# A change to a kernel

A Trainium2 kernel in raw Bass. Each change is traced through the code before it is run; then its result is given, and at the end why.

## The inputs

From the reference program:

~~~python
D_MODEL = 1024
BATCH = 1
SEQ = 512
DEPTH = 2
A_HEADS = 4
A_HEAD_DIM = 64
A_WIDTH = A_HEADS * 2 * A_HEAD_DIM
Q_BLOCK = 128
B_WIDTH = 512
B_GROUPS = 4
B_GROUP_DIM = B_WIDTH // B_GROUPS
B_CHUNK = 128
C_HEADS = 8
C_HEAD_DIM = 64
C_WIDTH = C_HEADS * C_HEAD_DIM
C_PATTERNS = ((128, 1), (512, 4), (2048, 16))
C_BLOCK = 128
N_BRANCH = 3
BRANCH_WIDTH = 512
IN_COLS = 4 * A_WIDTH + 3 * B_WIDTH + 4 * C_WIDTH + N_BRANCH * D_MODEL
ROPE_THETA = 500000.0
ROPE_FRAC = 4
EPS = 1e-6
HEAD_DIM = 64
GROUP_HEADS = 4
GROUP_WIDTH = GROUP_HEADS * HEAD_DIM
N_GROUPS = 4
MIX_WIDTH = N_GROUPS * GROUP_WIDTH
BLOCK = 128
NEG_INF = -1e30
FOX_H = GROUP_HEADS
FOX_BIAS_INIT = 3.0
MLA_H = GROUP_HEADS
MLA_Q_RANK = D_MODEL // 4
MLA_KV_RANK = D_MODEL // 8
MLA_NOPE = HEAD_DIM
MLA_ROPE = HEAD_DIM // 2
MLA_V = HEAD_DIM
ROPE_THETA_2 = 10000.0
SB_H = GROUP_HEADS
SWA_H = GROUP_HEADS
SWA_KV_H = 2
WINDOW = 128
D_FF = ((8 * D_MODEL + 767) // 768) * 256
ALPHA = (2.0 * DEPTH) ** 0.25
def setup_inputs(seed=0):
    out = dict(first_inputs(seed))
    for name, value in second_inputs(seed + 1).items():
        if name != "x":
            out[name + "_2"] = value
    return out
def setup_inputs(seed=0):
    import zlib
    import numpy as np
    out = dict(_drawn_inputs(seed))
    spreads = {}
    factors = {'lam_k1': 2.705,
     'lam_q2': 2.928,
     'subln_g': 3.949,
     'sgu_ln_g': 7.19,
     'sgu_ln_b': 8.0,
     'fox_b_f_2': 64.0,
     'mla_g_q_2': 8.0,
     'mla_g_kv_2': 7.242,
     'swa_sinks_2': 7.216,
     'mix_g_2': 5.257}
    for name, (base, spread) in spreads.items():
        noise = np.random.default_rng([zlib.crc32(name.encode()), seed]).standard_normal(out[name].shape)
        drawn = base * np.exp(spread * noise) if base else spread * noise
        out[name] = __import__('jax').numpy.asarray(drawn.astype(out[name].dtype))
    for name, factor in factors.items():
        out[name] = (out[name] * factor).astype(out[name].dtype)
    return out
~~~

## The kernel

This version passes the check below. Parts that the changes do not touch are left out, as marked.

~~~python
import math
from contextlib import ExitStack
import concourse.bass as bass
from concourse import mybir
F32 = mybir.dt.float32
F32R = mybir.dt.float32r
I32 = mybir.dt.int32
ALU = mybir.AluOpType
ACT = mybir.ActivationFunctionType
AX = mybir.AxisListType
DEPTH = 2
SEQ = 512
D = 1024
P = 128
NB = SEQ // P
# ... lines 16 to 23 left out
HD = 64
# ... lines 25 to 33 left out
B2_PACKED = (("wq0",), ("wk",), ("wv",), ("cq0",), ("cq1",), ("wq1",), ("ckv",), ("kr",), ("uq0", "uqr", "uk0", "uv0"), ("sq0",),
# ... lines 35 to 49 left out
C_INV = C_SEL + 4 * P
C_KEEP = C_INV + 8
M_CAUSAL, M_STRICT = 0, P
M_MULT = 2 * P
M_WIDTH = M_MULT + SEQ
P1_NORM, P1_SUBLN, P1_LAM, P1_INIT, P1_KEEP = 0, 8, 9, 9 + 4 * HD, 10 + 4 * HD
P1_COLS = 11 + 4 * HD
P2_GQ, P2_GKV, P2_MIX, P2_BF, P2_SINK = 0, 2, 3, 11, 12
P2_GIN, P2_BIN, P2_G1, P2_B1 = 16, 24, 32, 40
P2_COLS = 48
COLS = max(P1_COLS, P2_COLS)
ROWP = 2048
class Steps:
    def __init__(self, eng, sem):
        self.eng, self.sem, self.n = eng, sem, 0
    def __call__(self, ins):
        ins.then_inc(self.sem, 1)
        self.n += 1
        return self.n
    def wait(self, value=None):
        self.eng.wait_ge(self.sem, self.n if value is None else value)
TOTAL1 = {"unit_done": B1_UNITS, "tile_out0": 20 + 3 * KD, "tile_out1": 20 + 3 * KD, "tok_ready": 3 * (NB - 1), "tok_out": 2 * NB,
          "r_ready": 16, "r_out": 16, "rot_loaded0": 64 * N_ATT, "rot_loaded1": 64 * N_ATT, "qk_ready": 2 * N_ATT, "qk_placed": 96 * N_ATT,
          "scores_ready": 64, "max_ready": 64, "probs_ready": 64, "probs_normed": 32, "t_ready": 48, "t_out": 48,
          "pv_done": 32, "o_out": N_ATT, "sq_ready": N_A, "rs_ready": N_A, "z_ready": 4 + N_ATT, "v_ready": NB,
# ... lines 75 to 81 stand in the diff
          "latent_ready": 3, "gu_ready": 22}
class Counts:
    def __init__(self, names, stage):
        self.names, self.ones, self.twos = names, min(stage, DEPTH), max(stage - DEPTH, 0)
    def __call__(self, sem, value):
        name = self.names.get(sem.num, "")
        return self.ones * TOTAL1.get(name, 0) + self.twos * TOTAL2.get(name, 0) + value
def program(nc, x_in, pos_in, const_in, mask_in, swa_in, rope2_in, col_in, w_in, row1_in,
            row2_in, out):
    ctx = ExitStack()
    with ctx:
        base = nc.sbuf_base
        top = [(base + 31) // 32 * 32]
        addr = {}
        def sb(name, shape, dt=F32, at=None):
            size = 4
            for s in shape[1:]:
                size *= s
            offset = top[0] if at is None else at
            addr[name] = offset
            if at is None:
                top[0] += (size + 31) // 32 * 32
            return nc.alloc_sbuf_tensor_at(name, shape, dt, offset=offset)
        names = {}
# ... lines 106 to 143 left out
        rope_b = sb("rope_b", [P, SEQ])
# ... lines 145 to 173 left out
        k_lo = [[sb(f"k_lo{2 * i + m}", [P, SEQ], F32R, at=at) for m, at in enumerate(pair)]
                for i, pair in enumerate(((addr["ks0"], addr["ks1"]), (addr["rope_b"], addr["const"] + 4 * C_SEL)))]
        q_lo = sb("q_lo", [P, SEQ], F32R, at=addr["qs0"])
        sq_tmp = rope_b
        sq_hi = sb("sq_hi", [P, SEQ], F32R, at=addr["rope_b"])
# ... lines 179 to 205 left out
        small_done = sem("small_done")
        unit_done = sem("unit_done")
        tile_out = [sem(f"tile_out{b}") for b in range(2)]
        tok_ready = sem("tok_ready")
        tok_out = sem("tok_out")
# ... lines 211 to 223 left out
        r_ready = sem("r_ready")
        r_out = sem("r_out")
        rot_loaded = [sem(f"rot_loaded{i}") for i in range(2)]
        rot_cleared = sem("rot_cleared")
        qk_ready = sem("qk_ready")
# ... lines 229 to 256 left out
        gate_in = sem("gate_in")
        key_placed = sem("key_placed")
        rope_split = sem("rope_split")
# ... lines 260 to 277 left out
        KR_AT = B2_RING.index(("kr",))
        KR_UNITS = [first_unit(DEPTH + layer) + KR_AT for layer in range(DEPTH)]
        EXCHANGED = {B2_WO + 3: B2_WO + 4, B2_WO + 4: B2_WO + 3}
        def stored_at(n):
# ... lines 282 to 284 left out
            n += EXCHANGED.get(unit, unit) - unit
# ... lines 286 to 303 left out
        def block_of(h, half, tb):
            return h[:, 4 * half:4 * half + 4, tb * P:(tb + 1) * P]
        def by_k(bank):
            return bank[:, :].rearrange("p (k t) -> p k t", t=P)
        def normed(e, tb, half):
            return (NB + 1) * e + tb + 1 + (half if tb == NB - 1 else 0) - 1 if e else tb + 1
        def place(e, tb, half):
            return 2 * NB * e + (2 * tb + half if e else NB * half + tb) + 1
        def entry_transpose(pe, e, tb, src, halves=(0, 1)):
# ... lines 313 to 318 left out
            for half in halves:
                if half and e and tb == NB - 1:
                    pe.wait_ge(norm_in, normed(e, tb, 1))
                for k in range(4):
                    last = nc.tensor.transpose(entry_banks(e, tb)[half][:, k * P:(k + 1) * P],
                                               src[:, (4 * half + k) * P:(4 * half + k + 1) * P], ident)
                last.then_inc(xt_ready, 1)
        def entry_hi(act, e, tb, halves=(0, 1)):
            for half in halves:
                act.wait_ge(xt_ready, place(e, tb, half))
                nc.scalar.activation(block_of(h_hi, half, tb), by_k(entry_banks(e, tb)[half]), ACT.Copy).then_inc(xt_hi, 1)
        def entry_lo(dve, e, tb, halves=(0, 1)):
            for half in halves:
                dve.wait_ge(xt_hi, place(e, tb, half))
                nc.vector.tensor_tensor(block_of(h_lo, half, tb), by_k(entry_banks(e, tb)[half]),
                                        block_of(h_hi, half, tb).bitcast(F32), ALU.subtract).then_inc(xt_lo, 1)
# ... lines 335 to 365 left out
        def tile_part(pe, n, b, before, ks, kt=KD, mov=None, at=0, done=unit_done):
# ... lines 367 to 406 left out
        def tok_unit(pe, n0, j, units, kts, st_hi, st_lo, before, banks=TOK):
            split_wait(pe, n0 + j)
            for tb in range(NB):
                if j == 0 and before:
                    pe.wait_ge(tok_out, before - NB + tb + 1)
                last = tok_block(n0 + j, j, tb, kts, st_hi, st_lo, banks)
                if j == units - 1 and tb < NB - 1:
                    last.then_inc(tok_ready, 1)
# ... lines 415 to 419 left out
        def tok_group_by_block(pe, n0, units, kts, st_hi, st_lo, before, operand, after, banks=TOK):
# ... lines 421 to 425 left out
        def tok_rest_by_block(pe, n0, units, kts, st_hi, st_lo, after, banks=TOK):
            for tb in range(NB):
# ... lines 428 to 433 left out
                if tb < NB - 1:
                    last.then_inc(tok_ready, 1)
                after(tb)
        def tok_wait(dve, before, tb, n_end):
            if tb < NB - 1:
                dve.wait_ge(tok_ready, before + tb + 1)
# ... lines 440 to 485 left out
        def masked_max(bank, mask, to, low):
            return nc.vector.tensor_tensor_reduce(out=to, in0=bank, in1=mask, scale=-1.0, scalar=3.0e38,
# ... lines 488 to 492 left out
        SWA, MLA, SB, FOX = range(4)
        KIND = (SWA, SWA, MLA, MLA, SB, SB, FOX, FOX)
        SOFTMAX = {0: 0, 1: 1, 2: 2, 3: 3, 6: 4, 7: 5}
        SB0 = KIND.index(SB)
# ... lines 497 to 501 left out
        PARTS, ENDS = {}, {}
        queue = [(name, k) for name in B2_TILES[3:] for k in range(B2_KT.get(name, KD))]
        for step in range(STEPS):
            for half in range(2):
                PARTS[step, half], queue = queue[:QUOTA[step][half]], queue[QUOTA[step][half]:]
                ENDS[step, half] = [name for name, k in PARTS[step, half] if k == B2_KT.get(name, KD) - 1]
        assert not queue
        TILE = {name: t for t, name in enumerate(B2_TILES)}
        WHERE = {}
        DONE = {}
        for n, unit in enumerate(B2_RING):
            at = 0
            for name in unit:
                WHERE[name] = (n, at)
                at += B2_KT.get(name, KD)
                before = sum(signal is small_done for signal, _ in DONE.values())
                DONE[name] = (unit_done, n + 1) if name == unit[-1] else (small_done, before + 1)
        PREFIX = {SWA: "w", MLA: "u", SB: "s", FOX: "f"}
        LATE = {0: "wv", 2: "cq", 4: "ckv", 7: "uv0", 10: "uv1", 11: "e1", 14: "sv0", 18: "sv1", 19: "e3",
                22: "fv0", 27: "e5", 28: "fv1"}
        R2 = {name: i for i, name in enumerate([LATE[step] for step in sorted(LATE)] + ["e7"])}
        ROTATE2 = {5: "kr", 6: "qr"}
        GATE_STEP = 13
        rot2 = {"kr": rope_b, "qr": nrm}
        STACK = 3 * 32
# ... lines 527 to 533 stand in the diff
        assert len(R1) == TOTAL1["r_out"] and len(R2) == TOTAL2["r_out"]
        assert sum(signal is small_done for signal, _ in DONE.values()) == TOTAL2["small_done"]
        vw_t = ext[3][:, :].rearrange("p (b c) -> p b c", c=P)
        DEST = {"wq0": wq_t[0], "wq1": wq_t[1], "wk": wk_t, "ckv": ckv_t, "cq0": cq_t[0], "cq1": cq_t[1],
                "kr": raw_t[0], "uqr": raw_t[1], "uq0": qs[0], "uq1": qs[1], "uk0": ks[0], "uk1": ks[1],
                "sq0": wq_t[0], "sq1": cq_t[0], "sk0": wk_t, "sk1": ckv_t,
                "fq0": qs[0], "fq1": qs[1], "fk0": ks[0], "fk1": ks[1],
                "wv": raw_t[1], "uv0": raw_t[0], "uv1": raw_t[1], "sv0": raw_t[0], "sv1": raw_t[1],
                "fv0": raw_t[0], "fv1": raw_t[1]}
        def q_name(a):
            return f"{PREFIX[KIND[a]]}q{a % 2}"
        def k_name(a):
            return "wk" if KIND[a] == SWA else f"{PREFIX[KIND[a]]}k{a % 2}"
        def v_name(a):
            return "wv" if KIND[a] == SWA else f"{PREFIX[KIND[a]]}v{a % 2}"
        def v_of(a):
            return vw_t if KIND[a] == SWA else vs[a % 2]
        def head_of(a, m):
            i = a % 2
            return i + 2 * m if KIND[a] == SWA else 2 * i + m
        def first_key(a, qb):
            return max(0, qb - 1) * P if KIND[a] == SWA else 0
        def u_of(a, qb, m):
            return 8 * SOFTMAX[a] + 2 * qb + m
        def w_of(a, j):
            return 8 * (a - SB0) + 2 * j
        def banks(a, qb):
            if KIND[a] == SB:
                return (S, T)[qb % 2]
            return PT if a == N_ATT - 1 and qb % 2 == 0 else S
        def probs_at(a, qb):
            return sz if KIND[a] == FOX and qb % 2 else prob
# ... lines 566 to 573 left out
        assert not any(PARTS[step, half] for step in range(TAIL, STEPS) for half in range(2))
        OUT_FILL = {TAIL + 2: 0, TAIL + 3: 1}
        OUT_AT = (ext[0], ext[1], ext[0], ext[1], ext[0], ext[1], ext[3], rope_a)
        def step_before(a, qb, steps=1):
            return divmod(NB * a + qb - steps, NB) if NB * a + qb >= steps else None
        def is_sb(step):
            return step >= 0 and KIND[step // NB] == SB
        mla_scale = (HD + HD // 2) ** -0.5
        def sync_program(sp):
# ... lines 583 to 588 left out
                    gates = stored_at(n) - KR_AT + GATES_AT
                    for unit, cols in ((stored_at(n), slice(32, P)), (gates, slice(0, 32))):
                        sp.dma_start(raw[:, :, cols], w_in[unit, :, :].rearrange("p (k c) -> p k c", c=P)[:, :, cols]) \
                          .then_inc(raw_loaded[r % RAW], 16)
                    return
                sp.dma_start(raw_w[r % RAW][:, :], w_in[stored_at(n), :, :]).then_inc(raw_loaded[r % RAW], 16)
            def load_extra(e, freed):
                sp.wait_ge(unit_done, freed)
                for i in range(2):
                    n = FIRST_OF[e] + i
                    sp.dma_start(raw_of(n), w_in[stored_at(n), :, :]).then_inc(extra_loaded[i], 16)
            sp.dma_start(const[:, 0:2 * P], const_in[:, 0:2 * P]).then_inc(ident_loaded, 16)
            sp.dma_start(colp[:, :], col_in[0, :, :]).then_inc(cols_loaded, 16)
            for tb in range(NB):
                sp.dma_start(x[:, tb, :], x_in[tb * P:(tb + 1) * P, :]).then_inc(x_loaded[tb], 16)
                if tb < 2:
                    load(tb)
            load(2)
            load(3)
            sp.dma_start(cos[:, :].bitcast(I32), pos_in.partition_broadcast(P)).then_inc(pos_loaded, 16)
            sp.dma_start(const[:, C_INV:C_KEEP], const_in[:, C_INV:C_KEEP]).then_inc(inv_loaded, 16)
            sp.dma_start(const[:, 2 * P:C_SEL], const_in[:, 2 * P:C_SEL]).then_inc(params_loaded, 16)
            sp.dma_start(rowp[:, :], row1_in[0, :, :]).then_inc(rows_loaded, 16)
            sp.dma_start(causal[:, SEQ - P:SEQ], mask_in[:, M_CAUSAL:M_CAUSAL + P]).then_inc(masks_loaded, 16)
# ... lines 613 to 621 stand in the diff
                    for which, tile in enumerate("qk"):
                        if head_unit(tile, f) == n:
                            sp.wait_ge(tile_out[n % 2], at(tile_out[n % 2], before1(n) + 1))
                            exchange(rot_t[which], raw_t[which], which, HD, 8)
            def place1(at, n):
                for f in range(N_ATT):
                    for which, tile in enumerate("qk"):
                        if head_unit(tile, f) == n:
                            sp.wait_ge(qk_ready, at(qk_ready, 2 * f + which + 1))
                            for m in range(2):
                                own, other = slice(HD * m, HD * m + HD), slice(HD * (1 - m), HD * (2 - m))
                                dst = (k_two if which else q_two)[f % 2][m]
                                src = dst if which else q_lo
                                sp.dma_start(dst[other, :].bitcast(F32), src[own, :].bitcast(F32)).then_inc(qk_placed, 16)
                                if which:
                                    lo = k_lo[f % 2][m]
                                    sp.dma_start(lo[other, :].bitcast(F32), lo[own, :].bitcast(F32)).then_inc(qk_placed, 16)
            def exchange2(at, n):
                for which, (name, tile) in enumerate((("kr", "kr"), ("qr", "uqr"))):
                    if WHERE[tile][0] == n:
                        t = TILE[tile]
                        sp.wait_ge(tile_out[t % 2], at(tile_out[t % 2], t // 2 + 1))
                        exchange(rot2[name], raw_t[which], which, 32, 16, 0 if which else 32)
                        if which:
                            sp.wait_ge(qk_ready, at(qk_ready, 1))
                            sp.dma_start(z_t[0:32, :], z_t[32:64, :]).then_inc(key_placed, 16)
            def place2(at, n):
                for i in range(2):
                    if WHERE["uqr"][0] + 1 + i == n:
                        sp.wait_ge(rope_split, at(rope_split, 2))
                        if i == 0:
                            sp.dma_start(kr_two[0:32, :].bitcast(F32), kr_two[32:64, :].bitcast(F32)).then_inc(stack_placed[0], 16)
                        for m in range(2):
                            j = 2 * m + i
                            for to, of in ((0, qr_hi), (32, qr_lo), (64, qr_hi)):
                                sp.dma_start(qr_two[j][to:to + 32, :].bitcast(F32), of[32 * j:32 * j + 32, :].bitcast(F32)) \
                                  .then_inc(stack_placed[i], 16)
            for stage in range(2 * DEPTH):
                layer, n0 = stage % DEPTH, first_unit(stage)
                at = Counts(names, stage)
                for n in range(n0 if stage else RAW, first_unit(stage + 1)):
# ... lines 663 to 686 left out
                    elif n == n0 + B2_FFN + 2 and stage + 1 < 2 * DEPTH:
                        sp.dma_start(colp[:, :], col_in[stage + 1, :, :]).then_inc(cols_loaded, 16)
                    elif n == n0 + B2_WO + 4:
                        load_extra(ENTRY_FF[layer], n0 + B2_WO + 2)
                    elif n == first_unit(stage + 1) - 4 and stage + 1 < 2 * DEPTH:
                        load_extra(ENTRY2[layer + 1], n0 + B2_PART[1])
                    elif n == n0 + B2_FFN + 6:
# ... lines 694 to 730 left out
        def tensor_block1(pe, layer):
            at, n0, e = Counts(names, layer), layer * B1_UNITS, ENTRY1[layer]
            def v_block(j, tb):
# ... lines 734 to 739 left out
                elif j == NB - 1:
                    last.then_inc(tok_ready, 1)
# ... lines 742 to 782 left out
            def mix(g):
                pe.wait_ge(vb_ready, at(vb_ready, 2 * NB))
                if g:
                    pe.wait_ge(r_out, at(r_out, g))
# ... lines 787 to 789 left out
                last.then_inc(r_ready, 1)
            def tile1(n, half):
                tile_part(pe, n0 + n, n % 2, at(tile_out[n % 2], before1(n)), range(4 * half, 4 * half + 4))
            for g in range(4):
                for j in range(2):
                    for half in range(2):
                        tile1(B1_UZ + 2 * g + j, half)
                if g:
                    mix(g - 1)
            def v_transpose(f):
                n = head_unit("v", f)
                pe.wait_ge(tile_out[n % 2], at(tile_out[n % 2], before1(n) + 1))
                pe.wait_ge(r_out, at(r_out, R1["v", f]))
                for b in range(NB):
                    last = nc.tensor.transpose(R[:, b * P:(b + 1) * P], raw_t[0][:, b * P:(b + 1) * P], ident)
                last.then_inc(r_ready, 1)
            def sum_squares(a):
                pe.wait_ge(sq_ready, at(sq_ready, a + 1))
                pe.wait_ge(r_out, at(r_out, R1["sum", a]))
                nc.tensor.matmul(R[:, :], ones_r[:, :], act_hi[:, 9, :], start=True, stop=False)
                nc.tensor.matmul(R[:, :], ones_r[:, :], sq_lo[:, :], start=False, stop=True).then_inc(r_ready, 1)
# ... lines 811 to 834 left out
            def pv(a, qb):
                if qb == 0:
                    pe.wait_ge(r_out, at(r_out, R1["v", a] + 1))
# ... lines 838 to 848 left out
            def fill(a, qb, half):
                if fill_of(a, qb):
                    tile1(head_unit(*fill_of(a, qb)), half)
# ... lines 852 to 868 left out
            def gate_early(step):
                if step in GATE_EARLY:
                    if 0 in GATE_EARLY[step]:
                        pe.wait_ge(r_out, at(r_out, R1["v", LAST] + 1))
                    gate(0, 0, GATE_EARLY[step])
            for tile, f in (("q", 0), ("k", 0), ("v", 0), ("q", 1)):
# ... lines 875 to 878 left out
                elif tile == "q":
                    mix(3)
                tile1(n, 1)
            for a in range(N_ATT):
                for qb in range(NB):
# ... lines 884 to 896 left out
                    use, f = LATE1.get((a, qb), (None, 0))
                    if use == "v":
                        v_transpose(f)
                    elif use == "sum":
# ... lines 901 to 930 left out
            tok_group_by_block(pe, n0 + B1_OUT + 4, 4, KD, mrg_hi, mrg_lo, at(tok_out, NB), (merged, at(merged, 0)), after)
        def scalar_block1(act, st, layer):
# ... lines 933 to 955 left out
            else:
                cast_to(act, n0 + 1)
                for tb in range(NB):
                    act.wait_ge(tok_out, at(tok_out, tb - NB + 1))
# ... lines 960 to 972 left out
            for tb in range(NB):
                if tb < NB - 1:
                    act.wait_ge(tok_ready, at(tok_ready, tb + 1))
# ... lines 976 to 981 left out
                elif layer == 0 and tb == NB - 1:
# ... lines 983 to 1010 left out
            def raw_copy(tile, f):
                n = head_unit(tile, f)
                act.wait_ge(unit_done, n0 + n + 1)
                if tile == "q" and f:
                    act.wait_ge(r_ready, at(r_ready, R1["v", f - 1] + 1))
                elif tile == "k" and f:
                    act.wait_ge(qk_ready, at(qk_ready, 2 * f))
                elif tile == "v":
                    act.wait_ge(qk_ready, at(qk_ready, 2 * f + 1))
                nc.scalar.activation(raw_t[tile == "k"][:, :], PT[n % 2][:, :], ACT.Copy,
                                     scale=HD ** -0.5 if tile == "q" else 1.0).then_inc(tile_out[n % 2], 1)
            def v_copy(f):
                act.wait_ge(r_ready, at(r_ready, R1["v", f] + 1))
                if f >= 2:
                    act.wait_ge(pv_done, at(pv_done, 4 * (f - 1)))
                nc.scalar.activation(vs[f % 2][:, :, :], R[:, :].rearrange("p (b c) -> p b c", c=P), ACT.Copy) \
                  .then_inc(r_out, 1)
# ... lines 1028 to 1040 left out
            def output_rstd(a):
                act.wait_ge(r_ready, at(r_ready, R1["sum", a] + 1))
                nc.scalar.activation(nrm[:, :], R[:, :], ACT.Ln, scale=1.0 / P, bias=EPS).then_inc(r_out, 1)
                act.wait_ge(r_out, at(r_out, R1["sum", a] + 1))
# ... lines 1045 to 1071 left out
            for a in range(N_ATT):
                for qb in range(NB):
# ... lines 1074 to 1081 left out
                    if LATE1.get(before, ("", 0))[0] == "v":
# ... lines 1083 to 1085 left out
                    if before:
                        pT_copy(*before)
                        if LATE1.get(before, ("", 0))[0] == "sum":
# ... lines 1089 to 1115 left out
        def first_entry(dve, e, n, lam_dots):
# ... lines 1117 to 1120 left out
            def norm_half(tb, half):
                rms_scale(dve, e, tb, slice(SEQ * half, SEQ * (half + 1)), norm_in if half else first_half)
# ... lines 1123 to 1146 left out
        def vector_block1(dve, st, layer):
            at, n0, e = Counts(names, layer), layer * B1_UNITS, ENTRY1[layer]
            def residual(tb, c=1):
                if layer:
                    tok_wait(dve, at(tok_ready, (NB - 1) * (c - 2)), tb, n0)
                    cols = slice(c * SEQ, (c + 1) * SEQ)
                    nc.vector.tensor_tensor(x[:, tb, cols], x[:, tb, cols], TOK[tb][:, :], ALU.add).then_inc(tok_out, 1)
# ... lines 1154 to 1230 left out
            for g in range(4):
# ... lines 1232 to 1237 left out
                elif layer == 0 and g == 1:
                    fixed_tables()
                dve.wait_ge(r_ready, at(r_ready, g + 1))
                bias = rowp[:, 2 * SEQ + g * P:2 * SEQ + (g + 1) * P].unsqueeze(1).to_broadcast([P, NB, P])
                nc.vector.tensor_tensor(rope_a[:, :].rearrange("p (c t) -> p c t", c=NB),
                                        R[:, :].rearrange("p (c t) -> p c t", c=NB), bias, ALU.add).then_inc(r_out, 1)
                dve.wait_ge(r_out, at(r_out, g + 1))
# ... lines 1245 to 1253 left out
            def rotate(tile, f):
                which = "qk".index(tile)
                dve.wait_ge(rot_loaded[which], at(rot_loaded[which], 64 * (f + 1)))
                two = (k_two if which else q_two)[f % 2]
                if which or f:
                    dve.wait_ge(qk_ready, at(qk_ready, 2 * f + which))
# ... lines 1260 to 1267 left out
                if which:
# ... lines 1269 to 1274 left out
                    last.then_inc(qk_ready, 1)
                else:
                    nc.vector.tensor_tensor(q_lo[:, :], rope_a[:, :], two[0][:, :].bitcast(F32), ALU.subtract) \
                      .then_inc(qk_ready, 1)
# ... lines 1279 to 1330 left out
            for a in range(N_ATT):
                for qb in range(NB):
# ... lines 1333 to 1339 left out
                    elif fill_of(*before):
# ... lines 1341 to 1345 left out
                    elif qb == 1 and a > N_A:
                        epilogue(a - 1, False)
                    elif qb == 3 and a > N_A:
# ... lines 1349 to 1377 left out
            for tb in range(NB):
                tok_wait(dve, at(tok_ready, NB - 1), tb, n0 + B1_OUT + 4)
                nc.vector.tensor_tensor(x[:, tb, 0:SEQ], x[:, tb, 0:SEQ], TOK[tb][:, :], ALU.add).then_inc(tok_out, 1)
        def tensor_block2(pe, layer):
            at, n0, e, ff = Counts(names, DEPTH + layer), first_unit(DEPTH + layer), ENTRY2[layer], ENTRY_FF[layer]
            def part(name, ks):
                t, (n, pos), kt, mov = TILE[name], WHERE[name], B2_KT.get(name, KD), None
# ... lines 1385 to 1393 left out
            def r_free(name):
                if R2[name]:
                    pe.wait_ge(r_out, at(r_out, R2[name]))
            def v_transpose(name):
# ... lines 1398 to 1401 left out
                last.then_inc(r_ready, 1)
            def sum_squares(name, squares):
# ... lines 1404 to 1411 left out
                last.then_inc(r_ready, 1)
            def operands_wait(a):
                tile_wait(q_name(a))
                tile_wait(k_name(a))
                if KIND[a] == FOX:
                    pe.wait_ge(gate_ready, at(gate_ready, 1))
                elif KIND[a] == MLA:
                    pe.wait_ge(qk_ready, at(qk_ready, 2))
                    pe.wait_ge(key_placed, at(key_placed, 16))
            def bank_wait(a, qb, m):
                if KIND[a] == SB:
# ... lines 1423 to 1427 left out
                    elif w == 2:
                        pe.wait_ge(t_out, at(t_out, u_of(SB0 - 1, NB - 1, 1) + 1))
                    else:
                        pe.wait_ge(sb_prob, at(sb_prob, w - 2))
                elif (a, qb) == (SB0 + 2, 0):
                    pe.wait_ge(sb_prob, at(sb_prob, w_of(a - 1, NB - 1)))
                elif (a, qb) == (N_ATT - 1, 0):
                    tile_wait([name for name in B2_TILES if TILE[name] % 2 == m][-1])
                elif a == N_ATT - 1:
                    pe.wait_ge(max_ready, at(max_ready, u_of(*step_before(a, qb, 2), m) + 1))
                elif a or qb:
                    pe.wait_ge(max_ready, at(max_ready, u_of(*step_before(a, qb), m) + 1))
            def scores(a, qb):
                kind, k0, k1 = KIND[a], first_key(a, qb), (qb + 1) * P
                nk, block_q = k1 - k0, slice(qb * P, (qb + 1) * P)
                if qb == 0:
                    operands_wait(a)
                q, k = DEST[q_name(a)], DEST[k_name(a)]
                S = banks(a, qb)
                for m in range(2):
                    bank_wait(a, qb, m)
                    rows = slice(HD * m, HD * m + HD)
                    last = nc.tensor.matmul(S[m][:, 0:nk], q[rows, block_q], k[rows, k0:k1], start=True, stop=(kind == SWA))
                    if kind == SWA:
                        last.then_inc(scores_ready, 1)
                for m in range(2):
                    h = head_of(a, m)
                    if kind == FOX:
# ... lines 1456 to 1462 stand in the diff
                    elif kind == MLA:
                        r0 = HD * m + 32 * (a % 2)
                        r = slice(r0, r0 + 32)
                        nc.tensor.matmul(S[m][:, 0:nk], qr_t[r, block_q], z_t[r, 0:nk], start=False, stop=True,
                                         tile_position=(r0, 0)).then_inc(scores_ready, 1)
            def probs_transpose(a, qb, m):
                u, nk = u_of(a, qb, m), (qb + 1) * P - first_key(a, qb)
                pe.wait_ge(probs_normed, at(probs_normed, u // 2 + 1))
                if u >= 2:
                    pe.wait_ge(t_out, at(t_out, u - 1))
                for b in range(nk // P):
                    last = nc.tensor.transpose(T[m][:, b * P:(b + 1) * P], pn[m][:, b * P:(b + 1) * P], ident)
                last.then_inc(t_ready, 1)
            def v_wait(a):
                pe.wait_ge(r_out, at(r_out, R2[v_name(a)] + 1))
                if a:
                    pe.wait_ge(o_out, at(o_out, a))
            def pv(a, qb):
                if qb == 0:
                    v_wait(a)
                b0 = first_key(a, qb) // P
                for m, b in head_block_order(2, range(b0, qb + 1), KIND[a] == FOX):
                    if b == b0:
                        pe.wait_ge(t_out, at(t_out, u_of(a, qb, m) + 1))
                    rows = slice(HD * m, HD * m + HD)
# ... lines 1488 to 1533 left out
            def fill(step, half):
                for name in dict.fromkeys(name for name, k in PARTS[step, half]):
                    part(name, [k for other, k in PARTS[step, half] if other == name])
            def late_work(name):
                if name == "cq":
                    sum_squares(name, sz[0])
                elif name == "ckv":
                    sum_squares(name, z_t)
                elif name[0] == "e":
# ... lines 1543 to 1550 left out
            for step in range(STEPS):
                if step < AHEAD_FROM:
                    step_scores(step)
                elif step + 1 < STEPS:
# ... lines 1555 to 1558 left out
                if step in OUT_FILL:
# ... lines 1560 to 1562 left out
                    pe.wait_ge(r_out, at(r_out, R2["fv1"] + 1))
# ... lines 1564 to 1591 left out
            for tb in range(NB):
                if tb == NB - 1:
                    pe.wait_ge(r_out, at(r_out, R2["e7"] + 1))
# ... lines 1595 to 1598 left out
            for tb in range(NB):
                last = tok_block(n0 + B2_WO + 4, 3, tb, KD, act_hi, act_lo, WO_BANKS[0])
                last.then_inc(tok_ready if tb < NB - 1 else unit_done, 1)
# ... lines 1602 to 1608 left out
            for hf in range(2):
# ... lines 1610 to 1617 left out
                for c in range(2):
# ... lines 1619 to 1621 left out
                    if hf and c:
                        tok_group_by_block(pe, at_unit, *args, at(tok_out, NB * g), operand, after_ff)
                    else:
                        tok_group(pe, at_unit, *args, at(tok_out, NB * g), operand)
        def scalar_block2(act, st, layer):
# ... lines 1627 to 1629 left out
            for tb in range(NB):
                if layer == 0:
                    act.wait_ge(tok_out, at(tok_out, tb - NB + 1))
# ... lines 1633 to 1647 left out
            def tile_copy(name):
                t = TILE[name]
                done_wait(name)
                if name == "uv0":
                    act.wait_ge(qk_ready, at(qk_ready, 1))
                elif name == "uv1":
                    act.wait_ge(qk_ready, at(qk_ready, 2))
# ... lines 1655 to 1659 left out
            def v_copy(name):
                act.wait_ge(r_ready, at(r_ready, R2[name] + 1))
                if name[0] in "sf":
                    a = KIND.index(SB if name[0] == "s" else FOX) + int(name[2])
                    act.wait_ge(pv_done, at(pv_done, NB * (a - 1)))
                dst = vw_t if name == "wv" else vs[int(name[2])][:, :, :]
                nc.scalar.activation(dst, R[:, :].rearrange("p (b c) -> p b c", c=P), ACT.Copy).then_inc(r_out, 1)
            def rstd(name, dst, width):
                act.wait_ge(r_ready, at(r_ready, R2[name] + 1))
                nc.scalar.activation(dst[:, :], (S[1] if name == "e7" else R)[:, :], ACT.Ln, scale=1.0 / width, bias=EPS).then_inc(r_out, 1)
                act.wait_ge(r_out, at(r_out, R2[name] + 1))
# ... lines 1671 to 1683 left out
            def softmax_exp(a, qb, m):
                u, nk, c = u_of(a, qb, m), (qb + 1) * P - first_key(a, qb), 2 * qb + m
                act.wait_ge(max_ready, at(max_ready, u + 1))
                if KIND[a] == SWA:
# ... lines 1688 to 1726 left out
            def gate_log():
                act.wait_ge(gate_in, at(gate_in, 1))
# ... lines 1729 to 1741 left out
            for step in range(STEPS):
                a, qb = divmod(step, NB)
                ended = ENDS.get((step - 1, 1), [])
                tiles_out(ended)
                late = LATE.get(step - 1, "")
# ... lines 1747 to 1750 left out
                elif late == "ckv":
                    rstd("ckv", z_t, P)
                elif late[:1] == "e":
# ... lines 1754 to 1756 left out
                if LATE.get(step) == "ckv":
# ... lines 1758 to 1763 left out
                if LATE.get(step) == "cq":
# ... lines 1765 to 1768 left out
                elif step:
# ... lines 1770 to 1819 left out
        def residual_sum(dve, before, n_end, c, scale, tb, sums, banks=TOK):
# ... lines 1821 to 1823 left out
            nc.vector.scalar_tensor_tensor(out=x[:, tb, cols], in0=x[:, tb, cols], scalar=scale,
                                           in1=banks[tb][:, :], op0=ALU.mult, op1=ALU.add, **acc).then_inc(tok_out, 1)
        def centre(dve, done, tb):
            dve.wait_ge(tok_out, done)
            nc.vector.tensor_scalar(small[:, 52 + tb:53 + tb], small[:, 2 * tb:2 * tb + 1],
                                    small[:, 2 * tb + 1:2 * tb + 2], -1.0 / D, ALU.add, ALU.mult).then_inc(ln_centre, 1)
        def last_down(dve, layer):
            at, n_end, g = Counts(names, DEPTH + layer), first_unit(DEPTH + layer + 1), 5
            def one(tb):
                residual_sum(dve, at(tok_ready, (NB - 1) * g), n_end, 1, 1.0, tb, True)
                centre(dve, at(tok_out, NB * g + tb + 1), tb)
                dve.wait_ge(ln_centre, NB * LN2[layer] + tb + 1)
            return one
        def vector_block2(dve, st, layer):
            at, n0, e, ff = Counts(names, DEPTH + layer), first_unit(DEPTH + layer), ENTRY2[layer], ENTRY_FF[layer]
            def last_out(tb):
                tok_wait(dve, at(tok_ready, -(NB - 1)), tb, n0)
                nc.vector.tensor_tensor(x[:, tb, SEQ:D], x[:, tb, SEQ:D], TOK[tb][:, :], ALU.add).then_inc(tok_out, 1)
            if layer == 0:
                dve.wait_ge(final_loaded, 16)
                rms_entry(dve, e, n0, last_out)
            else:
                ln_entry(dve, st, e, LN2[layer - 1], n0, last_down(dve, layer - 1))
            dve.wait_ge(cols_loaded, 16 * (DEPTH + layer + 1))
            if layer == 0:
                dve.wait_ge(sel_loaded, 16)
                st(nc.vector.tensor_copy(sel_r[:, :], const[:, C_SEL:C_SEL + 4 * P]))
# ... lines 1851 to 1856 stand in the diff
            def row_max(a, qb, m):
                u, c = u_of(a, qb, m), 2 * qb + m
                nm = small[:, 24 + c:25 + c]
                nk = (qb + 1) * P - first_key(a, qb)
                dve.wait_ge(scores_ready, at(scores_ready, u + 1))
                if u >= 2:
                    dve.wait_ge(probs_normed, at(probs_normed, u // 2 - (KIND[a] == FOX and not is_sb(NB * a + qb - 1))))
                if (a, qb) == (SB0 + 2, 0):
                    dve.wait_ge(sb_sp, at(sb_sp, TOTAL2["sb_sp"]))
                elif (a, qb) == (SB0 + 2, 1):
                    dve.wait_ge(sb_cum, at(sb_cum, TOTAL2["sb_cum"]))
                mask = swa[:, head_of(a, m), 2 * P - nk:2 * P] if KIND[a] == SWA else causal[:, SEQ - nk:SEQ]
                top_ = masked_max(banks(a, qb)[m][:, 0:nk], mask, probs_at(a, qb)[m][:, 0:nk], nm)
                if KIND[a] != SWA:
                    top_.then_inc(max_ready, 1)
                    return
                st.wait(st(top_))
                h = head_of(a, m)
                nc.vector.tensor_tensor(nm, nm, small[:, 48 + h:49 + h], ALU.min).then_inc(max_ready, 1)
            def normalise(a, qb):
                u, nk = u_of(a, qb, 0), (qb + 1) * P - first_key(a, qb)
                l, r = small[:, 32 + 2 * qb:34 + 2 * qb], small[:, 40:42]
                dve.wait_ge(probs_ready, at(probs_ready, u + 2))
                if NB * a + qb > TAIL:
                    dve.wait_ge(probs_normed, at(probs_normed, u // 2))
                if KIND[a] == SWA:
                    st.wait(st(nc.vector.tensor_tensor(l, l, small[:, 44:46], ALU.add)))
                st.wait(st(nc.vector.reciprocal(r, l)))
                if u:
                    dve.wait_ge(t_ready, at(t_ready, u))
                if (a, qb) == (SB0 + 2, 0):
                    dve.wait_ge(sb_cum, at(sb_cum, TOTAL2["sb_cum"]))
                st.wait(st(nc.vector.tensor_scalar(pn[0][:, 0:nk], probs_at(a, qb)[0][:, 0:nk], small[:, 40:41], None, ALU.mult)))
# ... lines 1890 to 1896 stand in the diff
                nc.vector.tensor_tensor(dst[:, :], rope_a[:, :], rot[:, :], ALU.add).then_inc(qk_ready, 1)
            def split_key():
                high, low = slice(32, 64), slice(64, 96)
                st(nc.vector.tensor_copy(kr_two[high, :], z_t[high, :]))
                st.wait(st(nc.vector.tensor_copy(kr_two[low, :], z_t[low, :])))
                nc.vector.tensor_tensor(kr_two[low, :], z_t[low, :], kr_two[low, :].bitcast(F32), ALU.subtract).then_inc(rope_split, 1)
            def split_query():
                st.wait(st(nc.vector.tensor_copy(qr_hi[:, :], qr_t[:, :])))
                nc.vector.tensor_tensor(qr_lo[:, :], qr_t[:, :], qr_hi[:, :].bitcast(F32), ALU.subtract).then_inc(rope_split, 1)
            def scaled_split(src, gain, rs, i, ready, count):
                st.wait(st(nc.vector.scalar_tensor_tensor(out=ytmp[:, :], in0=src[:, :], scalar=gain, in1=rs[:, :],
                                                          op0=ALU.mult, op1=ALU.mult)))
                st.wait(st(nc.vector.tensor_copy(act_hi[:, i, :], ytmp[:, :])))
                nc.vector.tensor_tensor(act_lo[:, i, :], ytmp[:, :], act_hi[:, i, :].bitcast(F32), ALU.subtract) \
                  .then_inc(ready, 1)
                dve.wait_ge(ready, at(ready, count))
            def query_latents(i):
                scaled_split(cq_t[i], colp[:, P2_GQ + i:P2_GQ + i + 1], sz[0], 8 + i, latent_ready, 1 + i)
            def group_norm(t):
                if t % 2 == 0:
                    dve.wait_ge(rs_ready, at(rs_ready, SQUARES[f"e{t + 1}"]))
                scaled_split(OUT_AT[t], colp[:, P2_MIX + t:P2_MIX + t + 1], nrm, t, y_ready, t + 1)
            def gate_logits():
                t = TILE["kr"]
                dve.wait_ge(tile_out[t % 2], at(tile_out[t % 2], t // 2 + 1))
                nc.vector.tensor_scalar(sz[0][0:4, :], raw_t[0][0:4, :], colp[0:4, P2_BF:P2_BF + 1], -1.0,
                                        ALU.add, ALU.mult).then_inc(gate_in, 1)
# ... lines 1924 to 1934 left out
            def sb_softplus_sum(a, j):
# ... lines 1936 to 1938 left out
                elif w == 2:
# ... lines 1940 to 1969 left out
            for step in range(STEPS):
                a, qb = divmod(step, NB)
                late, made = LATE.get(step, ""), LATE.get(step - 1, "")
                ended = ENDS.get((step - 1, 1), [])
                if "kr" in ended:
# ... lines 1975 to 1977 left out
                elif step <= TAIL:
                    row_max(a, qb, 0)
                    row_max(a, qb, 1)
                if LATE.get(step - 2) == "cq":
                    query_latents(1)
                for name in (*ENDS.get((step - 1, 0), []), *ended):
                    if step < TAIL:
                        next_split(name)
                if made == "cq":
                    normalise(a, qb)
                if is_sb(step) and qb == 0:
                    if a > SB0:
                        dve.wait_ge(sb_cum, at(sb_cum, w_of(a, 0)))
                    sb_clear()
                elif is_sb(step):
                    sb_add(*divmod(step - 1, NB))
                if made == "cq":
                    dve.wait_ge(rs_ready, at(rs_ready, SQUARES["cq"]))
                    query_latents(0)
                elif made == "ckv":
                    dve.wait_ge(rs_ready, at(rs_ready, SQUARES["ckv"]))
                    scaled_split(ckv_t, colp[:, P2_GKV:P2_GKV + 1], z_t, 10, latent_ready, 3)
                if ROTATE2.get(step - 1) == "kr":
                    rotate("kr", 0, z_t)
                elif ROTATE2.get(step - 1) == "qr":
                    rotate("qr", 1, qr_t)
                for tile, steps in ((0, 1), (1, 2)):
                    squared = LATE.get(step - steps, "")
                    if squared in ("e1", "e3"):
                        group_norm(int(squared[1]) - 1 + tile)
                if TAIL <= step < STEPS - 1:
                    row_max(N_ATT - 1, step + 1 - (STEPS - NB), 0)
# ... lines 2010 to 2021 stand in the diff
                    add_and_split(LATE[step + 1])
                if "kr" in ENDS[step, 0]:
                    gate_logits()
                if step == GATE_STEP + 1:
                    gate_sums()
                if step == TAIL:
                    split_to(dve, n0 + B2_WO + 2)
            group_norm(4)
            group_norm(5)
            split_to(dve, n0 + B2_WO + 3)
            add_and_split("e7")
            split_to(dve, n0 + B2_WO + 4)
            group_norm(6)
            group_norm(7)
            split_to(dve, n0 + B2_WO + 7)
            def last_mix(tb):
                residual_sum(dve, at(tok_ready, NB - 1), n0 + B2_WO + 8, 1, ALPHA, tb, True, WO_BANKS[1])
                centre(dve, at(tok_out, NB + tb + 1), tb)
                dve.wait_ge(ln_centre, NB * LN1[layer] + tb + 1)
            for tb in range(NB):
                residual_sum(dve, at(tok_ready, 0), n0 + B2_WO + 5, 0, ALPHA, tb, True, WO_BANKS[0])
            ln_entry(dve, st, ff, LN1[layer], n0 + B2_FFN, last_mix)
            for hf in range(2):
                units, tiles = n0 + B2_PART[hf], FF_PARTS[hf]
                done = [tiles_before + FF_FIRST[hf] for tiles_before in MIX_TILES]
# ... lines 2047 to 2057 left out
                for c in range(2 - hf):
                    g, end = 2 + 2 * hf + c, units + 2 * tiles + tiles // 2 * (c + 1)
                    split_to(dve, end + 1)
                    for tb in range(NB):
                        dve.wait_ge(tok_out, at(tok_out, NB * g))
                        residual_sum(dve, at(tok_ready, (NB - 1) * g), end, c, 1.0 if hf else ALPHA, tb, hf == 1)
# ... lines 2064 to 2138 left out
def _block2_units(np, w_in, w_uq, w_ukv, w_o, w_gate, w_up, w_down):
# ... lines 2140 to 2142 left out
    tiles = {"gates": cat(cols(768, 4), np.zeros((D, P - 4), w_in.dtype)),
             "wk": cols(2212), "wv": cols(2340), "ckv": cols(1028), "cq0": cols(772), "cq1": cols(900),
             "kr": cat(*[cols(1156, 32)] * 4), "uqr": q3[:, [0, 2, 1, 3], HD:].reshape(2 * P, P)}
# ... lines 2146 to 2153 left out
    for names in B2_PACKED:
        parts = [_t_unit(np, tiles[name])[:, :B2_KT.get(name, KD) * P] for name in names]
# ... lines 2156 to 2170 left out
def _constants(np):
# ... lines 2172 to 2178 left out
    for at, width, half in ((C_ROPE1, HD, HD // 8), (C_ROPE2, 32, 16)):
        for p in range(P):
            d = p % width
            if d < half:
                c[p + half, at + p] = -1
            elif d < 2 * half:
                c[p - half, at + p] = 1
# ... lines 2186 to 2252 left out
~~~

## The check

Each version is built for the chip and then run in the instruction-level simulator with its race detector on. The run must end, and the outputs must be finite and agree with the reference within bounds. A version can fail by a data race, a semaphore race, a deadlock, NaN or inf, wrong values, a read of memory that it has not written, or a refusal by the build. The simulator fills memory that was never written with NaN and refuses most reads of bytes that still belong to an earlier tile.

## Change 1, to the kernel above

~~~diff
--- before.py
+++ after.py
@@ -75,7 +75,7 @@
           "vb_ready": 2 * NB, "y_ready": 12, "merged": KD, "stat_ready": 1, "lam_exp": 2,
           "sq_parts": N_A}
 TOTAL2 = {"unit_done": B2_UNITS, "tile_out0": MIX_TILES[0] + 22, "tile_out1": MIX_TILES[1] + 22,
-          "tok_ready": 6 * (NB - 1), "tok_out": 6 * NB, "small_done": 5, "r_ready": 13, "r_out": 13, "rot_loaded0": 128, "rot_loaded1": 128, "gate_in": 1, "key_placed": 16, "stack_placed0": 112, "stack_placed1": 96, "rope_split": 2, "qk_ready": 2,
+          "tok_ready": 6 * (NB - 1), "tok_out": 6 * NB, "small_done": 5, "r_ready": 13, "r_out": 13, "rot_loaded0": 96, "rot_loaded1": 128, "gate_in": 1, "key_placed": 16, "stack_placed0": 112, "stack_placed1": 96, "rope_split": 2, "qk_ready": 2,
           "scores_ready": 48, "max_ready": 48, "probs_ready": 48, "probs_normed": 24, "t_ready": 48, "t_out": 48,
           "pv_done": 32, "o_out": 8, "sq_ready": 6, "sq_parts": 5, "rs_ready": 6, "y_ready": 8, "sb_scores": 16,
           "sb_ln": 16, "sb_sp": 16, "sb_cum": 16, "sb_sum": 12, "sb_prob": 16, "gate_ln": 1, "gate_ready": 1,
@@ -527,7 +527,7 @@
         qr_two, kr_two = [act_hi[:, 4 + j, :] for j in range(4)], act_lo[:, 4, :]
         qr_hi, qr_lo = act_lo[:, 5, :], act_lo[:, 6, :]
         def stacked(a, qb):
-            return KIND[a] == MLA and (a % 2 == 1 or qb >= 2)
+            return KIND[a] == MLA and (a % 2 == 1 or qb == NB - 1)
         SQUARES = {"cq": 1, "ckv": 2, "e1": 3, "e3": 4, "e5": 5, "e7": 6}
         TWO_SQUARES = {"cq": 1, "e1": 2, "e3": 3, "e5": 4, "e7": 5}
         V_TILES = ("wv", "uv0", "uv1", "sv0", "sv1", "fv0", "fv1")
@@ -613,9 +613,8 @@
             sp.dma_start(mult[:, :], mask_in[:, M_MULT:M_MULT + SEQ]).then_inc(masks_loaded, 16)
             sp.dma_start(sbmask[:, :], mask_in[:, M_STRICT:M_STRICT + P]).then_inc(masks_loaded, 16)
             def exchange(dst, src, which, width, half, first=0):
-                for r in range(0, P, width):
-                    r0 = max(r, first)
-                    for to, of in ((r, r0 + half), (r + half, r0)):
+                for r in range(first, P, width):
+                    for to, of in ((r, r + half), (r + half, r)):
                         sp.dma_start(dst[to:to + half, :], src[of:of + half, :]).then_inc(rot_loaded[which], 16)
             def exchange1(at, n):
                 for f in range(N_ATT):
@@ -1456,7 +1455,7 @@
                         nc.tensor.matmul(S[m][:, 0:nk], sel_r[:, h * P:(h + 1) * P], cum_r[:, 0:nk],
                                          start=False, stop=True).then_inc(scores_ready, 1)
                     elif stacked(a, qb):
-                        if m == 0 and qb in (0, 2):
+                        if m == 0 and (qb == 0 or a % 2 == 0):
                             pe.wait_ge(stack_placed[a % 2], at(stack_placed[a % 2], (112, 96)[a % 2]))
                         nc.tensor.matmul(S[m][:, 0:nk], qr_two[2 * m + a % 2][0:STACK, block_q], kr_two[0:STACK, 0:nk],
                                          start=False, stop=True).then_inc(scores_ready, 1)
@@ -1851,6 +1850,7 @@
                 dve.wait_ge(rope2_loaded, 32)
                 st.wait(st(nc.vector.tensor_reduce(rot_sign, rope2, AX.X, ALU.add)))
                 st(nc.vector.tensor_scalar(sin[:, :], sin[:, :], rot_sign, -1.0, ALU.mult, ALU.mult))
+            st(nc.vector.memset(rope_b[0:32, :], 0.0))
             for h in range(4):
                 st(nc.vector.tensor_scalar(small[:, 48 + h:49 + h], colp[:, P2_SINK + h:P2_SINK + h + 1], -1.0, None, ALU.mult))
             st.wait()
@@ -1890,7 +1890,7 @@
                 nc.vector.tensor_scalar(pn[1][:, 0:nk], probs_at(a, qb)[1][:, 0:nk], small[:, 41:42], None, ALU.mult) \
                   .then_inc(probs_normed, 1)
             def rotate(name, buf, dst):
-                dve.wait_ge(rot_loaded[buf], at(rot_loaded[buf], 128))
+                dve.wait_ge(rot_loaded[buf], at(rot_loaded[buf], 128 if name == "qr" else 96))
                 rot = rot2[name]
                 st(nc.vector.tensor_tensor(rope_a[:, :], raw_t[buf][:, :], cos[:, :], ALU.mult))
                 st.wait(st(nc.vector.tensor_tensor(rot[:, :], rot[:, :], sin[:, :], ALU.mult)))
@@ -2010,12 +2010,10 @@
                     row_max(N_ATT - 1, step + 1 - (STEPS - NB), 1)
                 if not is_sb(step) and made != "cq":
                     normalise(a, qb)
-                if ROTATE2.get(step - 1) == "kr":
-                    dve.wait_ge(qk_ready, at(qk_ready, 1))
-                    split_key()
-                elif ROTATE2.get(step - 1) == "qr":
+                if ROTATE2.get(step - 1) == "qr":
                     dve.wait_ge(qk_ready, at(qk_ready, 2))
                     split_query()
+                    split_key()
                 if late == "cq":
                     add_squares("cq", *sz)
                 elif LATE.get(step + 1, "")[:1] == "e":
~~~

### Trace

1. Hunks in order.
- H1: `TOTAL2["rot_loaded0"]` goes from 128 to 96; per-layer base of `rot_loaded[0]`.
- H2: `stacked(a, qb)` for even MLA `a` starts at `qb == NB - 1` (3) instead of `qb >= 2`; selects the matmul onto `S[m]`, operands `qr_t`/`z_t` or `qr_two`/`kr_two`.
- H3: `exchange` loops from `first`; touches `rope_b`, `nrm`, `raw_t`, `rot_t`, `rot_loaded`.
- H4: the `stack_placed` wait on PE now fires at `m == 0 and (qb == 0 or a % 2 == 0)`.
- H5: new DVE `memset(rope_b[0:32, :], 0.0)` at the start of `vector_block2`, both layers.
- H6: `rotate` waits for 96 on `rot_loaded[0]`, 128 on `rot_loaded[1]`.
- H7: `split_key()` moves from step 6 to step 7, after `split_query()`; touches `kr_two`, `z_t`, `qk_ready`, `rope_split`.

2. DMA counts (H1, H3, H6). For "kr" the call is `exchange(rope_b, raw_t[0], 0, 32, 16, 32)`. Now r = 32, 64, 96, two DMAs each: 6 × 16 = 96. Before, r = 0 was included with r0 = 32: 128. For "qr", first = 0: r = 0, 32, 64, 96 give 128. `exchange1` uses first = 0, so r0 equalled r already; r = 0, 64 give 4 × 16 = 64, matching `64 * (f + 1)`. With `TOTAL1` = 64 × 8 = 512, the kr wait is 2 × 512 + 96 = 1120 in stage 2 and 1024 + 96 + 96 = 1216 in stage 3. Both equal the full count of DMAs issued by then, so no partial count meets them.

3. Rows 0:32 of `rope_b` lose their DMA writer, while `rotate` still runs `tensor_tensor(rot[:, :], rot[:, :], sin[:, :], ALU.mult)` over 128 partitions. Is the first read covered? The memset writes these rows under the name `rope_b`, and the `st.wait()` after the `for h in range(4)` loop waits for DVE step count n, which includes the memset. Every later DVE access follows its completion. The operand is fp32 SBUF from partition 0, legal for VectorE. In layer 1 the memset repeats.

4. Do rows 0:32 matter in value? `z_t[0:32]` becomes `raw_t[0][0:32] * cos + 0`. The loader fills weight columns `slice(0, 32)` of that unit from `gates`, so these rows are finite gate logits and zero padding. Afterwards `sp.dma_start(z_t[0:32, :], z_t[32:64, :]).then_inc(key_placed, 16)` overwrites them after `qk_ready` ≥ 1, and PE waits `key_placed` in `operands_wait`. The values are discarded.

5. Is the memset ordered against earlier users of those bytes? Aliases at `addr["rope_b"]` are `k_lo[1][0]`, `sq_tmp` and `sq_hi`. In block 1, `place1` DMAs into `k_lo[1][0]` rows 64:128 from rows 0:64, and PE reads it for scores. The memset follows `rms_entry(dve, e, n0, last_out)`, whose `last_out` calls `tok_wait` on `tok_ready` from block 1's final output matmuls. The Trainium skill, "PSUM — Partial Sum Buffer", states that matmuls start and complete in program order, so earlier PE reads are finished. The `qk_placed` waits are in lines left out. For layer 1, `ln_entry` with `last_down` waits likewise through `residual_sum` on the last down-projection of layer 0, which follows all attention matmuls. The earlier-user side closes on these waits.

6. Can anything rewrite `rope_b[0:32]` between the memset and `rotate("kr", ...)` at step 6, or race with the memset? A PE or ACT use of `sq_tmp`/`sq_hi` in block 2 ("cq" at step 2, "ckv" at step 4) would follow DVE signals issued after the memset, such as `max_ready`. The users of these aliases in block 2 are in lines left out. The printed `sum_squares` calls use `sz[0]` and `z_t`, not `rope_b`. No printed line writes those rows in that window. The exchange DMAs write rows 32:128 only, disjoint from the memset.

7. The stacked selection (H2, H4). `KIND` makes a = 2, 3 MLA, steps 8 to 15. For a = 2: qb 0, 1, 2 unstacked, qb 3 stacked, and the wait `stack_placed[0] >= 112` fires at m = 0 since `a % 2 == 0`. For a = 3: all stacked; qb 0 waits `stack_placed[1] >= 96`; qb 1 to 3 do not wait, and the dropped second wait at qb 2 was for the same value. Counts: i = 0 gives 1 + 6 DMAs = 112, i = 1 gives 96. The `kr_two[0:32]` DMA counts on `stack_placed[0]`, which PE passed at (2, 3) before a = 3 begins. Each stacked read stays behind its wait.

8. The new unstacked case (2, 2). It runs `matmul(S[m][:, 0:384], qr_t[r, 256:384], z_t[r, 0:384], tile_position=(r0, 0))` with r0 = 0 for m = 0 and 64 for m = 1. Different row tiles go to different tensors `S[0]`, `S[1]`, as at qb 0 and 1. Inputs were waited for in `operands_wait(2)`. The reads of `qr_t` and `z_t` now last until step 10 instead of step 9. Who writes them next? Printed writers of `z_t`: `rstd("ckv", z_t, P)` at step 5, `rotate` at step 6, the `key_placed` DMA; `qr_t` is written at step 7. All are earlier. The addresses of `z_t` and `qr_t` are left out. At step 10 `LATE[11] = "e1"` calls `add_and_split("e1")` on DVE, and this comes after `row_max(2, 2, m)`, which waits `scores_ready` ≥ u + 1 = 21 and 22 (u = 16 + 4 + m), incremented by these very matmuls. DVE writes from step 10 on are therefore behind the reads. ACT work at step 10 ahead of its `max_ready` wait is left out. The result equals the stacked form up to rounding: plain fp32 against hi/lo pieces.

9. The moved `split_key` (H7). The removed `dve.wait_ge(qk_ready, at(qk_ready, 1))` is subsumed by the wait for 2 at step 7. It reads `z_t[32:64]` and `z_t[64:96]`; the `key_placed` DMA reads rows 32:64 and writes 0:32, so no write overlaps. `rope_split` still reaches 2, both increments from DVE, and SP waits `at(rope_split, 2)`, which needs both. The writes to `kr_two` rows 32:96 come later than before, so earlier users of `act_lo[:, 4, :]` stay finished. Neighbours: `split_query` ends writing `qr_lo` (`act_lo[:, 6, :]`), and `split_key` begins with copies into another slice; its `st.wait` precedes the subtraction that reads `kr_two[low]`. Both inputs of that subtraction start at partition 64.

10. Deadlock? `rope_split` reached 2 at step 7 after `split_query` before; it now does so three DVE instructions later, with only `split_key`'s own `st.wait` between. PE needs `stack_placed[0]` at step 11 instead of step 10, later than before. SP's waits are unchanged. No new cycle forms.

11. Weighing. Counts agree at 96, 128, 112 and 96, and no printed line gives a certain fault. The riskiest new access is the memset of `rope_b[0:32]` on aliased bytes, closed behind by the `tok_ready` waits of the entry and ahead by `st.wait()`. Second is the longer read of `z_t`/`qr_t` at (2, 2), closed for DVE by the `scores_ready` wait in `row_max`. A race through an unseen alias remains possible. The version is expected to pass.

Verdict before the run: it passes the check (chance of passing: 76 in 100).

### Result

The version passed the check.

## Why change 1 passed

A near version read memory that it had not written, or went out of bounds:

~~~text
RuntimeError: Attempt to read data for sbuf tensor rope_b_102 (id: 59) accessed memory that's potentially conflicting with
  - k_lo2_144 (line 104, 
~~~

From that version to this one:

~~~diff
--- before.py
+++ after.py
@@ -1851,4 +1851,5 @@
                 st.wait(st(nc.vector.tensor_reduce(rot_sign, rope2, AX.X, ALU.add)))
                 st(nc.vector.tensor_scalar(sin[:, :], sin[:, :], rot_sign, -1.0, ALU.mult, ALU.mult))
+            st(nc.vector.memset(rope_b[0:32, :], 0.0))
             for h in range(4):
                 st(nc.vector.tensor_scalar(small[:, 48 + h:49 + h], colp[:, P2_SINK + h:P2_SINK + h + 1], -1.0, None, ALU.mult))
~~~

The weak place is `rope_b` rows 0:32. With `for r in range(first, P, width)` and first = 32, the "kr" exchange writes rows 32:128 only (6 DMAs, 96 on `rot_loaded[0]`), while `rotate` still reads all 128 partitions in `tensor_tensor(rot[:, :], rot[:, :], sin[:, :], ALU.mult)`.

`k_lo[1][0]`, named `k_lo2`, is allocated at `addr["rope_b"]` and used in block 1. The near version lacks `st(nc.vector.memset(rope_b[0:32, :], 0.0))`, and its message names this pair: a read of `rope_b_102` over bytes conflicting with `k_lo2_144`. The message does not name the instruction; it is likely that multiplication in `rotate("kr", 0, z_t)`.

The deciding rule comes from the message and the check: most reads are refused while their bytes still belong to another tensor. Before the change the r = 0 trip of `exchange` rewrote these rows under the name `rope_b`. Now the memset does, and the `st.wait()` after the `for h in range(4)` loop puts its completion ahead of the read.

The product is then added into `z_t[0:32]`, which `sp.dma_start(z_t[0:32, :], z_t[32:64, :])` overwrites before PE reads it in `scores`. Stale finite rows would therefore likely be discarded on a chip (not run).

The trace in hindsight. Step 3 decided it: rows 0:32 lost their DMA writer, and the memset with `st.wait()` covers the read; step 5 named the alias `k_lo[1][0]` that the near version's message reports. The counts hold on recount: 96, 128, 1120, 1216, 112, 96, and 21 and 22 on `scores_ready`.

Steps 5, 6 and 8 rested on left-out lines: the `qk_placed` waits, block 2's users of `sq_tmp` and `sq_hi`, the addresses of `z_t` and `qr_t`. Step 8 took `qr_t` and `z_t` as plain fp32 without their declarations. The pass settles these doubts for the simulated run only.

To carry over. When a change drops a DMA that filled part of an SBUF tensor, list the rows each remaining reader covers and check that every row is written under that tensor's name after the last use of any alias that shares its bytes, even where the result is later overwritten.
